# A change to a kernel

A Trainium2 kernel in Tile. Each change is traced through the code before it is run; then its result is given, and at the end why.

## The inputs

From the reference program:

~~~python
D_MODEL = 2048
BATCH = 1
SEQ = 256
DEPTH = 1
MLA_HEADS = 8
MLA_NOPE = 128
MLA_ROPE = 64
MLA_QK = MLA_NOPE + MLA_ROPE
MLA_V = 128
Q_LORA = 512
KV_LORA = 256
ROPE_THETA = 10000.0
Q_BLOCK = 128
ML_HEADS = 8
ML_DQK = 128
ML_DV = 128
ML_CONV = 4
ML_CHUNK = 64
F_BIAS_LO = 3.0
F_BIAS_HI = 6.0
MLA_W = MLA_HEADS * MLA_V
ML_W = ML_HEADS * ML_DV
N_GROUPS = 4
EXP_PER_GROUP = 8
N_EXPERTS = N_GROUPS * EXP_PER_GROUP
TOP_K = 2
D_FF_EXPERT = 512
EPS = 1e-6
IN_SIZES = (Q_LORA, KV_LORA, MLA_ROPE, 2 * ML_HEADS * ML_DQK, ML_HEADS * ML_DV, ML_W, ML_HEADS, ML_HEADS, D_MODEL, D_MODEL)
IN_COLS = Q_LORA + KV_LORA + MLA_ROPE + 2 * ML_HEADS * ML_DQK + ML_HEADS * ML_DV + ML_W + 2 * ML_HEADS + 2 * D_MODEL
kernel_name = "hybrid_mla_mlstm_hmoe_adaln"
~~~

The reference program's inputs, by name, type and shape:

~~~text
x: float32 [1, 256, 2048]
c: float32 [1, 2048]
positions: int32 [1, 256]
w_ada: float32 [1, 2048, 12288]
b_ada: float32 [1, 12288]
norm_mix_g: float32 [1, 2048]
w_in: float32 [1, 2048, 9040]
q_a_norm_g: float32 [1, 512]
w_uq: float32 [1, 512, 1536]
kv_a_norm_g: float32 [1, 256]
w_ukv: float32 [1, 256, 2048]
q_norm_g: float32 [1, 192]
k_norm_g: float32 [1, 192]
conv_w: float32 [1, 4, 2048]
conv_b: float32 [1, 2048]
b_mlstm_gates: float32 [1, 2, 8]
mlstm_norm_g: float32 [1, 1024]
w_proj_a: float32 [1, 1024, 2048]
w_proj_b: float32 [1, 1024, 2048]
w_out: float32 [1, 2048, 2048]
norm_ffn_g: float32 [1, 2048]
w_group: float32 [1, 2048, 4]
b_group: float32 [1, 4]
w_router: float32 [1, 2048, 32]
b_router: float32 [1, 32]
w_gate_e: float32 [1, 32, 2048, 512]
w_up_e: float32 [1, 32, 2048, 512]
w_down_e: float32 [1, 32, 512, 2048]
~~~

## The kernel

This version passes the check below. Parts that the changes do not touch are left out, as marked.

~~~python
from contextlib import ExitStack
import numpy as np
import concourse.bass as bass
import concourse.tile as tile
from concourse import mybir
from concourse._compat import with_exitstack
F32 = mybir.dt.float32
F32R = mybir.dt.float32r
I32 = mybir.dt.int32
U32 = mybir.dt.uint32
AF = mybir.ActivationFunctionType
ALU = mybir.AluOpType
AX = mybir.AxisListType
PSUM = bass.MemoryType.PSUM
P = 128
T = 256
D = 2048
KT = D // P
H = 8
EPS = 1e-6
NE = 32
NEG = -1.0e30
HEAD_QK = 4
A2_BUFS = 40
B2 = 12
SKIP = [1, 1]
AHEAD = 6
ADA_NUM, ADA_DEN = 3, 7
GATE_AHEAD = 4
HEAD_N = 7 + HEAD_QK
def _slots(*spec):
    out, n = {}, 0
    for name, w in spec:
        out[name] = slice(n, n + w)
        n += w
    return out, n
COLS, NCOLS = _slots(("b_ada", 96), ("mix_g", 16), ("qa_g", 4), ("kva_g", 2), ("qn_g", 1), ("qr_g", 1), ("kn_g", 1),
                     ("kr_g", 1), ("conv_w", 64), ("conv_b", 16), ("ml_g", 8), ("ffn_g", 16), ("gate_b", 16),
                     ("route_b", 36), ("inv", 1), ("cond", 16))
CONST, NCONST = _slots(("ident", 128), ("ones", 128), ("ustrict", 128), ("iota1", 128), ("giota", 32), ("eiota", 32),
                       ("ltmask", 32), ("static", 32), ("ecol", 1), ("scol", 1))
MASKS, NMASKS = _slots(("causal", 128), ("mask_st", 384), ("upper", 256), ("rot", 128), ("dup", 128), ("sel8", 64))
DENSE = 0
HEAVY = [("dense", 0), ("dense", 1), ("dense", 2), ("stack", 3, 1), ("stack", 4, 1), ("stack", 5, 1), ("stack", 6, 1)]
LIGHT = [("stack", 15, 4), ("stack", 19, 4), ("stack", 23, 4), ("stack", 27, 4), ("stack", 7, 2), ("stack", 9, 2),
         ("stack", 11, 2), ("stack", 13, 2)]
@with_exitstack
def decoder_layer_kernel(ctx, tc, xT, c, pos, cols_d, const_d, mask_d, w_ada, w_head, w_half, w_blk, w_mlv, w_pa, w_pb, w_out,
                         w_uq, w_ukv, w_rt, w_gu, w_dn, outT, probe=lambda *a: None):
    nc = tc.nc
    act, vec, pe, pool = nc.scalar, nc.vector, nc.tensor, nc.gpsimd
    ctx.enter_context(tc.manual_schedule(engines={mybir.EngineType.SP}))
    keep = ctx.enter_context(tc.tile_pool(name="keep", bufs=1))
    psum = ctx.enter_context(tc.tile_pool(name="psum", bufs=8, space=PSUM))
    big = ctx.enter_context(tc.tile_pool(name="big", bufs=9))
    w4 = ctx.enter_context(tc.tile_pool(name="w4", bufs=3))
    def bank(name):
        return psum.tile([P, 512], F32, name=name, tag="bank")
    def u8(name, dt=F32):
        return big.tile([P, 2048], dt, name=name, tag="u8")
    def flat(x):
        return x.rearrange("p a t -> p (a t)")
    def by2(x):
        return x.rearrange("p (a t) -> p a t", t=T)
    xs = keep.tile([P, KT, T], F32, name="xs")
    cols = keep.tile([P, NCOLS], F32, name="cols")
    const = keep.tile([P, NCONST], F32, name="const")
    mod = keep.tile([P, 96], F32, name="mod")
    gs = keep.tile([P, 2, KT], F32, name="gs")
    bada1 = keep.tile([P, 96], F32, name="bada1")
    epsc = keep.tile([P, 1], F32, name="epsc")
    rstd2 = keep.tile([P, T], F32, name="rstd2")
    lsb = keep.tile([36, T], F32, name="lsb")
    lcol = keep.tile([36, 1], F32, name="lcol")
    lg = keep.tile([P, 2, 40], F32, name="lg")
    def col(name, i=0, n=1, p0=0, p1=P):
        s = COLS[name].start + i
        return cols[p0:p1, s:s + n]
    def con(name, a=0, b=None, p1=P):
        s = CONST[name]
        return const[:p1, s.start + a:(s.stop if b is None else s.start + b)]
    ident, ones = con("ident"), con("ones")
    cond = u8("cond")
# ... lines 84 to 92 left out
    def ada(i):
        raw = u8("raw")
        nc.sync.dma_start(raw, w_ada[i])
        vec.scalar_tensor_tensor(raw, raw, 1.0, cond, op0=ALU.mult, op1=ALU.mult, accum_out=mod[:, i:i + 1])
    def ada_bias(a, b):
        vec.tensor_tensor(mod[:, a:b], mod[:, a:b], col("b_ada", a, b - a), op=ALU.add)
    def ada_gain(which, k0, k1, base, g):
        s = slice(base + k0, base + k1)
        if k1 - k0 == 1:
            vec.tensor_scalar(gs[:, which, k0:k1], mod[:, s], bada1[:, s], col(g, k0), op0=ALU.add, op1=ALU.mult)
        else:
            vec.tensor_tensor(gs[:, which, k0:k1], mod[:, s], bada1[:, s], op=ALU.add)
            vec.tensor_tensor(gs[:, which, k0:k1], gs[:, which, k0:k1], col(g, k0, k1 - k0), op=ALU.mult)
    def rsqrt(out, ssum, n):
        act.activation(out, ssum, AF.Ln, bias=epsc, scale=1.0 / n)
        act.activation(out, out, AF.Exp, scale=-0.5)
    phase_a = ExitStack()
    a1 = phase_a.enter_context(tc.tile_pool(name="a1", bufs=1))
    a2 = phase_a.enter_context(tc.tile_pool(name="a2", bufs=A2_BUFS))
    masks = a1.tile([P, NMASKS], F32, name="masks")
    nc.scalar.dma_start(masks, mask_d)
    def msk(name, a=0, b=None, p1=P):
        s = MASKS[name]
        return masks[:p1, s.start + a:(s.stop if b is None else s.start + b)]
    def t2(name, dt=F32):
        return a2.tile([P, 512], dt, name=name, tag="t2")
    def pair(name, dt=F32):
        return by2(t2(name, dt))
    def split(raw):
        n = raw.shape[-1]
        hi = w4.tile([P, 1024], F32R, name="whi", tag="whi")[:, :n]
        lo = w4.tile([P, 1024], F32R, name="wlo", tag="wlo")[:, :n]
        act.activation(hi, raw, AF.Copy)
        vec.tensor_tensor(lo, raw, hi.bitcast(F32), op=ALU.subtract)
        return hi, lo
    def split_act(src, name):
        hi, lo = pair(name + "h", F32R), pair(name + "l", F32R)
        act.activation(hi, src, AF.Copy)
        vec.tensor_tensor(lo, src, hi.bitcast(F32), op=ALU.subtract)
        return hi, lo
    def mm3(out, wh, wl, xh, xl, first, last):
        pe.matmul(out, wh, xh, start=first, stop=False)
        pe.matmul(out, wh, xl, start=False, stop=False)
        pe.matmul(out, wl, xh, start=False, stop=last)
# ... lines 137 to 149 left out
    def hhk(k):
        return hh[k // 8][:, k % 8]
    def hlk(k):
        return hl[k // 8][:, k % 8]
# ... lines 154 to 158 left out
    def step():
        while side:
            try:
                next(side[0])
                return
            except StopIteration:
                side.pop(0)
    def tick():
        ticks[0] += 1
        step()
        if headless[0] and rest_ada and (ticks[0] * ADA_NUM) // ADA_DEN > ((ticks[0] - 1) * ADA_NUM) // ADA_DEN:
            i = rest_ada.pop(0)
            ada(i)
            ada_done.get(i, lambda: None)()
    def emit():
        w, fn, after = pend.pop(0)
        fn(*w)
        if after:
            after()
        tick()
    def push(raw, fn, after=None):
        pend.append((split(raw), fn, after))
        if len(pend) > 1:
            emit()
    def flush():
        while pend:
            emit()
    def load(src):
        raw = u8("raw")
        nc.sync.dma_start(raw, src)
        return raw
    def push_block(raw, out, kt, xh, xl, after=None):
        for h in range(kt // 8):
            def fn(wh, wl, h=h):
                for k in range(8):
                    n = h * 8 + k
                    s = slice(k * P, (k + 1) * P)
                    mm3(out, wh[:, s], wl[:, s], xh(n), xl(n), n == 0, n == kt - 1)
            push(raw[:, h * 1024:(h + 1) * 1024], fn, after if h == kt // 8 - 1 else None)
    def evac(src, name, gain=None):
        t = t2(name)
        if gain:
            act.activation(t, src, AF.Identity, scale=col(gain))
        else:
            act.activation(t, src, AF.Copy)
        return by2(t)
    def square(src):
        t = t2("sq")
        act.activation(t, src, AF.Square)
        return by2(t)
    hb = [bank("hb") for _ in range((HEAD_N + 1) // 2)]
    hblk = [hb[i // 2][:, (i % 2) * T:(i % 2 + 1) * T] for i in range(HEAD_N)]
    part = {}
    def half_pair(src, half, after):
        raw = load(src[half])
        b = bank("hp")
        for i in range(2):
            push_block(raw[:, i * 1024:(i + 1) * 1024], b[:, i * T:(i + 1) * T], 8, lambda k: hhk(k + 8 * half),
                       lambda k: hlk(k + 8 * half), (lambda: after(b)) if i else None)
# ... lines 218 to 222 left out
                def fn(wh, wl, n0=g * 4 + q * 2):
                    for j in range(2):
                        n = n0 + j
                        k = n + 8 * half
                        ns = slice(j * 512, j * 512 + 512)
                        for tt in range(2):
                            ts = slice(tt * P, (tt + 1) * P)
                            pe.matmul(vb[tt], hhk(k)[:, ts], wh[:, ns], start=n == 0, stop=False)
                            pe.matmul(vb[tt], hlk(k)[:, ts], wh[:, ns], start=False, stop=False)
                            pe.matmul(vb[tt], hhk(k)[:, ts], wl[:, ns], start=False, stop=n == 7)
                push(raw[:, q * 1024:(q + 1) * 1024], fn, (lambda: after(vb)) if g == 1 and q == 1 else None)
            yield
    def keep_part(*keys):
        def after(bs):
            for key, b in zip(keys, bs if isinstance(bs, list) else [bs]):
                part[key] = t2("part")
                act.activation(part[key], b, AF.Copy)
        return after
    def add_part(*keys, then=None):
        def after(bs):
            for key, b in zip(keys, bs if isinstance(bs, list) else [bs]):
                vec.tensor_tensor(part[key], b, part[key], op=ALU.add)
            if then:
                then()
        return after
    def first_halves():
        for i in range(6):
            half_pair(w_half[i], 0, keep_part(("qk", i)))
            yield
        for nh in range(2):
            yield from v_half(nh, 0, keep_part(("v", nh, 0), ("v", nh, 1)))
        for i in range(4):
            half_pair(w_half[6 + i], 0, keep_part(("o", i)))
            yield
    trig = t2("trig")
    cs, sn = trig[:, :T], trig[:, T:]
    def rope_tables():
        pi = a2.tile([P, T], I32, name="pi", tag="t2")
# ... lines 261 to 275 left out
    cq, sqc, ckv, nar, qk = [], [], [], [], [None] * 8
    def conv(i, src):
        if qk[i // 2] is None:
            qk[i // 2] = pair("qk")
        t = qk[i // 2]
        y = t[:, i % 2]
        act.activation(y, src, AF.Identity, bias=col("conv_b", i), scale=col("conv_w", 48 + i))
        for s in (1, 2, 3):
            vec.scalar_tensor_tensor(y[:, s:], src[:, :T - s], col("conv_w", 16 * (3 - s) + i), y[:, s:],
                                     op0=ALU.mult, op1=ALU.add)
        if i % 2:
            act.activation(t, t, AF.Silu)
    def head_out():
        cq.extend(evac(hb[i], "cq") for i in range(2))
        ckv.append(evac(hb[2], "ckv"))
        nar.append(t2("nar"))
        act.activation(nar[0][:, :T], hblk[6], AF.Copy)
        sqc.extend(square(hb[i]) for i in range(3))
        yield
        for i in range(HEAD_QK):
            conv(i, hblk[7 + i])
            yield
        tc.keep_in_program_order(act.activation(trig, trig, AF.Sin))
    def after_head():
        headless[0] = True
        side.extend([head_out(), lora_norm(), k_rope()])
    rope_tables()
    def conv_pair(i):
        for j in range(2):
            conv(HEAD_QK + 2 * i + j, part["qk", i][:, j * T:(j + 1) * T])
            yield
# ... lines 307 to 318 left out
        for i, (src, g, rr) in enumerate(((cq[0], "qa_g", r[:, :T]), (cq[1], "qa_g", r[:, :T]), (ckv[0], "kva_g", r[:, T:]))):
# ... lines 320 to 325 left out
    vv, kro = [], []
    def rope(src, n):
        w = n * T
        rp = bank("rp")
        pe.matmul(rp[:, :w], msk("rot"), flat(src)[:, :w], start=True, stop=True)
        a, b = pair("ra"), pair("rb")
        for dst, s0, tr in ((a, src, cs), (b, by2(rp), sn)):
            vec.tensor_tensor(dst[:, :n], s0[:, :n], tr[:, None, :].to_broadcast([P, n, T]), op=ALU.mult)
        vec.tensor_tensor(a[:, :n], a[:, :n], b[:, :n], op=ALU.add)
        return a
    stat = {}
    SC = 192.0 ** -0.5
    def sel(h):
        return con("ident", h, h + 1, p1=8).to_broadcast([8, P])
    def head_stat(which, pr, sq, extra):
        for h in range(2):
            p0 = 64 * h
# ... lines 343 to 346 left out
        if which not in stat:
# ... lines 348 to 352 left out
    def q_rope(i):
        yield
        qr[i] = rope(qr[i], 2)
        yield
    def q_gemm():
        for ch in (2, 0, 1):
            raw = load(w_uq[ch])
            for half in range(2):
                b = bank("qb")
                def fn(wh, wl, b=b):
                    for j in range(2):
                        for k in range(4):
                            s = slice(j * 512 + k * P, j * 512 + (k + 1) * P)
                            xh, xl = cn[k // 2]
                            mm3(b[:, j * T:(j + 1) * T], wh[:, s], wl[:, s], xh[:, k % 2], xl[:, k % 2], k == 0, k == 3)
                def after(b=b, ch=ch, half=half):
                    s = square(b)
                    if ch == 2:
                        qr[half], sqr[half] = evac(b, "qr", "qr_g"), s
                        side.append(q_rope(half))
                    else:
                        pr = 2 * ch + half
                        qn[pr] = evac(b, "qn", "qn_g")
                        side.append(head_stat("q", pr, s, sqr[pr // 2][:, pr % 2]))
                push(raw[:, half * 1024:(half + 1) * 1024], fn, after)
    def k_rope():
        kb = bank("kb")
        pe.matmul(kb[:, :T], msk("dup", p1=64), nar[0][0:64, :T], start=True, stop=True)
        kd = t2("kd")
        vec.tensor_scalar(kd[:, :T], kb[:, :T], col("kr_g"), None, op0=ALU.mult)
        act.activation(kd[:, T:], kb[:, :T], AF.Square)
        kro.append(None)
        kro.append(kd[:, T:])
        yield
        kro[0] = rope(by2(kd), 1)[:, 0]
        yield
    rq = a1.tile([P, 2, 8], F32, name="rq")
    def qk_scale():
        rows = []
        for which in "qk":
            r = a2.tile([8, T], F32, name="rrow", tag="t2")
# ... lines 394 to 398 left out
        for tt in range(2):
# ... lines 400 to 413 left out
        xh, xl = cn[2]
        raw = load(w_ukv[0])
        for half in range(2):
            bs = [bank("kb") for _ in range(2)]
            def fn(wh, wl, bs=bs):
                for i in range(4):
                    for k in range(2):
                        s = slice(i * 256 + k * P, i * 256 + (k + 1) * P)
                        mm3(bs[i // 2][:, (i % 2) * T:(i % 2 + 1) * T], wh[:, s], wl[:, s], xh[:, k], xl[:, k], k == 0, k == 1)
            def after(bs=bs, half=half):
                for i in range(2):
                    s = square(bs[i])
                    kn[2 * half + i] = evac(bs[i], "kn", "kn_g")
                    side.append(head_stat("k", 2 * half + i, s, kro[1]))
            push(raw[:, half * 1024:(half + 1) * 1024], fn, after)
        raw = load(w_ukv[1])
        for nh in range(2):
            vb = [bank("vb") for _ in range(2)]
            def fn(wh, wl, vb=vb):
                for k in range(2):
                    ns = slice(k * 512, k * 512 + 512)
                    for tt in range(2):
                        ts = slice(tt * P, (tt + 1) * P)
                        pe.matmul(vb[tt], xh[:, k, ts], wh[:, ns], start=k == 0, stop=False)
                        pe.matmul(vb[tt], xl[:, k, ts], wh[:, ns], start=False, stop=False)
                        pe.matmul(vb[tt], xh[:, k, ts], wl[:, ns], start=False, stop=k == 1)
            def after(vb=vb):
                row = []
                for tt in range(2):
                    v = t2("vv")
                    act.activation(v, vb[tt], AF.Copy)
                    row.append(v)
                vv.append(row)
            push(raw[:, nh * 1024:(nh + 1) * 1024], fn, after)
    def vslice(v, st, h):
        return v[h // 4][st][:, (h % 4) * P:(h % 4 + 1) * P]
    oT = [None] * 4
    def score(out, h, ts, ns):
        pr = h // 2
        pe.matmul(out, qn[pr][:, h % 2, ts], kn[pr][:, h % 2, ns], start=True, stop=False)
        pe.matmul(out, qr[pr // 2][:, pr % 2, ts], kr[pr][:, h % 2, ns], start=False, stop=True)
    def softmax(s, h0, nh, w, tt):
        sv = s.rearrange("p (h w) -> p h w", w=w)
        mx = a1.tile([P, 8], F32, name="mx", bufs=4)
        vec.tensor_reduce(mx[:, :nh], sv, axis=AX.X, op=ALU.max)
        vec.scalar_tensor_tensor(mx[:, :nh], mx[:, :nh], -1.0, rq[:, tt, h0:h0 + nh], op0=ALU.mult, op1=ALU.mult)
        for h in range(nh):
            act.activation(sv[:, h], sv[:, h], AF.Exp, bias=mx[:, h:h + 1], scale=rq[:, tt, h0 + h:h0 + h + 1],
                           accum_out=mx[:, 4 + h:5 + h])
        vec.reciprocal(mx[:, 4:4 + nh], mx[:, 4:4 + nh])
        vec.tensor_tensor(sv, sv, mx[:, 4:4 + nh, None].to_broadcast([P, nh, w]), op=ALU.mult)
        return sv
# ... lines 466 to 508 left out
    def ml_v():
        for nh in range(2):
            def then(nh=nh):
                mlv[nh] = [part["v", nh, 0], part["v", nh, 1]]
            for _ in v_half(nh, 1, add_part(("v", nh, 0), ("v", nh, 1), then=then)):
                pass
    ml = {}
    def ml_gates():
        li = a1.tile([P, 2, 8], F32, name="li")
        lf = a1.tile([P, 6, 16], F32, name="lf")
        gb = bank("gb")
        for tt in range(2):
# ... lines 521 to 531 left out
        vec.tensor_scalar(u, e, 1.0, None, op0=ALU.add)
# ... lines 533 to 535 left out
        vec.tensor_tensor(d, d, u, op=ALU.mult)
        vec.tensor_tensor(l, l, d, op=ALU.subtract)
        vec.tensor_scalar(f, f, 0.0, None, op0=ALU.min)
        vec.tensor_tensor(nlf, l, f, op=ALU.subtract)
# ... lines 540 to 555 left out
        acol = a1.tile([P, 2, 8], F32, name="acol")
        vec.tensor_tensor(acol, cb[:, 0:16].rearrange("p (a h) -> p a h", h=8), li, op=ALU.add)
        sc = [a2.tile([8, 384], F32, name=f"sc{i}", tag="t2") for i in range(2)]
# ... lines 559 to 565 left out
        m = a2.tile([8, 384], F32, name="mrow", tag="t2")
        vec.tensor_copy(m[:, 0:T], sc[i][:, P:])
        vec.tensor_copy(m[:, T:], sc[i][:, T:384])
        em = a2.tile([8, T], F32, name="em", tag="t2")
        vec.tensor_tensor(em, ab[:8, 0:T], m[:, 0:T], op=ALU.subtract)
        act.activation(em, em, AF.Exp)
        ml.update(acol=acol, m=m, em=em)
# ... lines 573 to 578 left out
    def ml_heads():
# ... lines 580 to 606 left out
        dn = a2.tile([8, T], F32, name="dn", tag="t2")
# ... lines 608 to 631 left out
    def pick(lst, i):
        return lambda k: lst[k // 2][i][:, k % 2]
    def pair_gemm(srcs, name, after):
        b = bank(name)
        for i in range(2):
            push_block(load(srcs[i]), b[:, i * T:(i + 1) * T], KT, hhk, hlk, (lambda: after(b)) if i else None)
    def proj_gemm(src, x, after):
        raw = load(src)
        b = bank("pjb")
        for i in range(2):
            push_block(raw[:, i * 1024:(i + 1) * 1024], b[:, i * T:(i + 1) * T], 8, pick(x, 0), pick(x, 1),
                       (lambda: after(b)) if i else None)
# ... lines 644 to 647 left out
        raw = u8("raw")[:, :HEAD_N * P]
# ... lines 649 to 656 left out
            def fn(wh, wl, j0=j0, j1=j1, k=k):
                for j in range(j0, j1):
                    s = slice((j - j0) * P, (j - j0 + 1) * P)
                    mm3(hblk[j], wh[:, s], wl[:, s], hhk(k), hlk(k), k == 0 and j % 2 == 0,
                        k == KT - 1 and (j % 2 == 1 or j == HEAD_N - 1))
# ... lines 662 to 665 left out
    for _ in firsts:
# ... lines 667 to 674 left out
    def gate_out(pr):
        def then():
            so[pr] = part["o", pr]
            act.activation(so[pr], so[pr], AF.Sigmoid)
        return add_part(("o", pr), then=then)
# ... lines 680 to 684 left out
    def gate(i):
        store, pr = (mixed, i) if i < 8 else (gated, i - 8)
        def after(b):
            store[pr] = t2("mx")
            act.activation(store[pr], b, AF.Sigmoid)
        pair_gemm([w_blk[2 * i + j] for j in range(2)], "ga", after)
    def proj(i):
        pr = i % 8
        src, w = (oT, w_pa) if i < 8 else (hm, w_pb)
        def after(b):
            t = mixed[pr] if i < 8 else gated[pr]
            vec.tensor_tensor(t, b, t, op=ALU.mult)
            if i >= 8:
                vec.tensor_tensor(t, t, mixed[pr], op=ALU.add)
                mxs[pr] = split_act(by2(t), "mx")
# ... lines 700 to 711 left out
    wr = a1.tile([P, KT * 36], F32, name="wr")
# ... lines 713 to 716 left out
    ahead = []
    def prefetch():
        n = len(ahead)
        ahead.append(load(w_gu[DENSE, n] if n < 8 else w_dn[DENSE, n - 8]))
    def logit(n, xg):
        yield
        pe.matmul(lb[:36, :T + 1], wr[:, n * 36:(n + 1) * 36], xg[:, :T + 1], start=n == 0, stop=n == KT - 1)
    for n in range(KT):
        b = bank("wo")
        def after(b=b, n=n):
            vec.scalar_tensor_tensor(xs[:, n], b[:, :T], mod[:, 32 + n:33 + n], xs[:, n], op0=ALU.mult, op1=ALU.add)
            sq = t2("sq") if n else accs
            act.activation(sq[:, :T], xs[:, n], AF.Square)
            if 0 < n < KT - 1:
                pool.tensor_tensor(accs[:, :T], accs[:, :T], sq[:, :T], op=ALU.add)
            xg = t2("xg")
            vec.tensor_scalar(xg[:, :T], xs[:, n], gs[:, 1, n:n + 1], None, op0=ALU.mult)
            pool.tensor_copy(xg[:, T:T + 1], mod[:, 48 + n:49 + n])
            last[0] = sq
            side.append(logit(n, xg))
        push_block(load(w_out[n]), b[:, :T], KT, pick(mxs, 0), pick(mxs, 1), after)
        if n >= KT - 6:
            prefetch()
    while len(ahead) < AHEAD:
        prefetch()
    flush()
    while rest_ada:
        tick()
    sb2 = bank("ss2")
    pe.matmul(sb2[:, :T], ones, accs[:, :T], start=True, stop=False)
    pe.matmul(sb2[:, :T], ones, last[0][:, :T], start=False, stop=True)
    rsqrt(rstd2, sb2[:, :T], D)
    while side:
        step()
    act.activation(lcol, lb[:36, T:T + 1], AF.Copy)
    vec.tensor_tensor(lsb, lb[:36, :T], rstd2[:36], op=ALU.mult)
    vec.tensor_scalar(lsb, lsb, lcol, None, op0=ALU.add)
    probe("hmh", *[o[0] for o in hm]); probe("hml", *[o[1] for o in hm])
    probe("mxh", *[o[0] for o in mxs]); probe("mxl", *[o[1] for o in mxs])
    probe("mod", mod); probe("x1", xs)
    phase_a.close()
    mo = ctx.enter_context(tc.tile_pool(name="mo", bufs=1, reuse_waits="tile"))
    big2 = ctx.enter_context(tc.tile_pool(name="big2", bufs=7, reuse_waits="tile"))
    b2 = ctx.enter_context(tc.tile_pool(name="b2", bufs=B2, reuse_waits="tile"))
    def s2(name, dt=F32):
        return b2.tile([P, 512], dt, name=name, tag="t2b")
    def v8(name, dt=F32):
        return big2.tile([P, 2048], dt, name=name, tag="u8b")
    turn = [0, 1, 9]
    def fetch(src):
        turn[0] += 1
        raw = v8("rawb") if (turn[0] * turn[1]) // turn[2] > ((turn[0] - 1) * turn[1]) // turn[2] else u8("raw")
        nc.sync.dma_start(raw, src)
        return raw
    def load_gu(e, ch):
        if isinstance(e, int):
            return ahead[ch] if ch < len(ahead) else fetch(w_gu[e, ch])
        return fetch(w_gu[bass.ds(e, 1), ch].rearrange("a p k -> p (a k)"))
    def load_dn(e, ch):
        if isinstance(e, int):
            return ahead[ch + 8] if ch + 8 < len(ahead) else fetch(w_dn[e, ch])
        return fetch(w_dn[bass.ds(e, 1), ch].rearrange("a p k -> p (a k)"))
    def small(name, shape, dt=F32):
        return mo.tile(shape, dt, name=name)
    gh = [v8("gh", F32R).rearrange("p (k t) -> p k t", t=T) for _ in range(2)]
    gl = [v8("gl", F32R).rearrange("p (k t) -> p k t", t=T) for _ in range(2)]
    h2r = [v8("h2r") for _ in range(2)]
    def ghk(k):
        return gh[k // 8][:, k % 8]
    def glk(k):
        return gl[k // 8][:, k % 8]
    def h2_tiles():
        for k in range(KT):
            hp = s2("hp")
            vec.scalar_tensor_tensor(hp[:, :T], xs[:, k], gs[:, 1, k:k + 1], rstd2, op0=ALU.mult, op1=ALU.mult)
            act.activation(hp[:, T:], hp[:, :T], AF.Identity, bias=mod[:, 48 + k:49 + k])
            act.activation(ghk(k), hp[:, :T], AF.Identity, bias=mod[:, 48 + k:49 + k])
            vec.tensor_tensor(glk(k), hp[:, T:], ghk(k).bitcast(F32), op=ALU.subtract)
            if k % 4 == 0:
                rb = [bank("rb") for _ in range(2)]
            for tt in range(2):
                pe.transpose(rb[tt][:, (k % 4) * P:(k % 4 + 1) * P], hp[:, T + tt * P:T + (tt + 1) * P], ident)
            if k % 4 == 3:
                s = slice((k - 3) * P, (k + 1) * P)
                act.activation(h2r[0][:, s], rb[0], AF.Copy)
                vec.tensor_copy(h2r[1][:, s], rb[1])
            yield
    R = {}
    def router():
        tb = bank("tb")
        for tt in range(2):
# ... lines 808 to 818 left out
        for tt in range(2):
# ... lines 820 to 822 left out
        for tt in range(2):
            vec.tensor_scalar(lm[:, tt], con("giota"), f8[:, 0, tt, 0:1], -NEG, op0=ALU.is_equal, op1=ALU.mult)
        vec.scalar_tensor_tensor(lm, lm, NEG, lg[:, :, 8:40], op0=ALU.add, op1=ALU.add)
        for tt in range(2):
# ... lines 827 to 830 left out
        A = small("A", [P, 2, 32])
        cb = small("cb", [P, 2, 32])
        for tt in range(2):
            for j in range(2):
                vec.tensor_scalar(oh[:, j, tt], con("eiota"), f8[:, 1, tt, j:j + 1], None, op0=ALU.is_equal)
        vec.tensor_tensor(A, oh[:, 0], oh[:, 1], op=ALU.add)
        yield
        nb = bank("nb")
        for tt in range(2):
            pe.matmul(nb[:32, 0:32], ones[:, 0:32], A[:, tt], start=tt == 0, stop=tt == 1)
        for tt in range(2):
            pe.matmul(nb[:32, 32:33], A[:, tt], ones[:, 0:1], start=tt == 0, stop=tt == 1)
        cnt = small("cnt", [32, 33])
        rk = small("rk", [32, 64])
        rank = small("rank", [32, 1])
        perm = small("perm", [32, 32])
        vec.tensor_tensor(cnt[:, 0:32], nb[:32, 0:32], con("static", p1=32), op=ALU.add)
        vec.tensor_tensor(cnt[:, 32:33], nb[:32, 32:33], con("scol", p1=32), op=ALU.add)
        vec.scalar_tensor_tensor(rk[:, 0:32], cnt[:, 0:32], cnt[:, 32:33], con("ltmask", p1=32), op0=ALU.is_equal, op1=ALU.mult)
        vec.scalar_tensor_tensor(rk[:, 32:64], cnt[:, 0:32], cnt[:, 32:33], rk[:, 0:32], op0=ALU.is_gt, op1=ALU.add,
                                 accum_out=rank)
        vec.tensor_scalar(perm, con("eiota", p1=32), rank, None, op0=ALU.is_equal)
        yield
        ob = bank("ob")
        pe.matmul(ob[0:1, 0:32], con("ecol", p1=32), perm, start=True, stop=True)
        order = small("order", [1, 32], I32)
        vec.tensor_copy(order, ob[0:1, 0:32])
        R["order"] = order
        yield
        vec.tensor_scalar(sc[:, :, 0:1], m8[:, 0, :, 0:1], -1.0, None, op0=ALU.mult)
        for tt in range(2):
            act.activation(ex[:, tt], lg[:, tt, 0:8], AF.Exp, bias=sc[:, tt, 0:1], accum_out=sc[:, tt, 1:2])
        vec.reciprocal(sc[:, :, 1:2], sc[:, :, 1:2])
        vec.tensor_tensor(sc[:, :, 2:3], m8[:, 1, :, 1:2], m8[:, 1, :, 0:1], op=ALU.subtract)
        act.activation(sc[:, :, 3:4], sc[:, :, 2:3], AF.Exp)
        vec.tensor_scalar(sc[:, :, 4:5], sc[:, :, 3:4], 1.0, None, op0=ALU.add)
# ... lines 867 to 869 left out
        for tt in range(2):
            vec.tensor_scalar(cb[:, tt], oh[:, 0, tt], sc[:, tt, 5:6], None, op0=ALU.mult)
            vec.scalar_tensor_tensor(cb[:, tt], oh[:, 1, tt], sc[:, tt, 6:7], cb[:, tt], op0=ALU.mult, op1=ALU.add)
        probe("comb", cb)
        pb = bank("pb")
        us = con("ustrict")
        pe.matmul(pb[:, 0:32], us, A[:, 0], start=True, stop=True)
        pe.matmul(pb[:, 32:64], ones, A[:, 0], start=True, stop=False)
        pe.matmul(pb[:, 32:64], us, A[:, 1], start=False, stop=True)
        qp = small("qp", [P, 2, 2, 32])
        vec.scalar_tensor_tensor(qp[:, 0], pb[:, 0:64].rearrange("p (a e) -> p a e", e=32), 1.0, A, op0=ALU.add, op1=ALU.mult)
        vec.tensor_copy(qp[:, 1], cb)
        yield
        qT = small("qT", [32, 2, T])
        qb = bank("qb")
        for j in range(2):
            for tt in range(2):
                pe.transpose(qb[:32, j * T + tt * P:j * T + (tt + 1) * P], qp[:, j, tt], ident)
        act.activation(flat(qT), qb[:32], AF.Copy)
        yield
        qs = small("qs", [P, 2, 2, 32])
        sb = bank("sb")
        for j in range(2):
            for tt in range(2):
                o = (j * 2 + tt) * 32
                pe.matmul(sb[:, o:o + 32], qT[:, j, tt * P:(tt + 1) * P], perm, start=True, stop=True)
        vec.tensor_copy(qs, sb[:, 0:128].rearrange("p (j a e) -> p j a e", j=2, a=2))
        R.update(qs=qs, qT=qT, perm=perm)
        yield
    reg = {}
    def expert(r):
        if r not in reg:
            reg[r] = nc.sync.value_load(R["order"][0:1, r:r + 1], min_val=0, max_val=NE - 1)
        return reg[r]
    def accumulate(d, src):
        vec.scalar_tensor_tensor(xs[:, d], src, mod[:, 80 + d:81 + d], xs[:, d], op0=ALU.mult, op1=ALU.add)
    def halves(raw):
        return [split(raw[:, i * 1024:(i + 1) * 1024]) for i in range(2)]
    def ahead1(gen):
        prev = None
        for item in gen:
            if prev is not None:
                yield prev
            prev = item
        yield prev
    def dense(e, weight_sel):
        gb = [bank("gu") for _ in range(4)]
        def gu():
            for ch in range(8):
                raw = load_gu(e(), ch)
                for a in range(2):
                    yield 2 * ch + a, split(raw[:, a * 1024:(a + 1) * 1024])
        for k, (wh, wl) in ahead1(gu()):
            for f in range(4):
                for u in range(2):
                    s = slice(u * 512 + f * P, u * 512 + (f + 1) * P)
                    mm3(gb[f][:, u * T:(u + 1) * T], wh[:, s], wl[:, s], ghk(k), glk(k), k == 0 and u == 0,
                        k == KT - 1 and u == 1)
            yield 0.5
        cw = bank("cw")
        pe.matmul(cw[:, :T], weight_sel(), R["qT"][:, 1], start=True, stop=True)
        wt = s2("wt")
        act.activation(wt[:, :T], cw[:, :T], AF.Copy)
        at = []
        for f2 in range(2):
            t = s2("at")
            for j in range(2):
                dst = t[:, j * T:(j + 1) * T]
                g = gb[2 * f2 + j]
                act.activation(dst, g[:, :T], AF.Silu)
                vec.tensor_tensor(dst, g[:, T:], dst, op=ALU.mult)
                vec.tensor_tensor(dst, dst, wt[:, :T], op=ALU.mult)
            th, tl = s2("ath", F32R), s2("atl", F32R)
            act.activation(th, t, AF.Copy)
            vec.tensor_tensor(tl, t, th.bitcast(F32), op=ALU.subtract)
            at.append((th, tl))
        yield "act"
        def dn():
            for ch in range(4):
                raw = load_dn(e(), ch)
                for a in range(2):
                    yield 2 * ch + a, split(raw[:, a * 1024:(a + 1) * 1024])
        for n, (wh, wl) in ahead1(dn()):
            if n % 2 == 0:
                bs = [bank("dd") for _ in range(2)]
            for d in range(4):
                o = bs[d // 2][:, (d % 2) * T:(d % 2 + 1) * T]
                for j in range(2):
                    f = (n % 2) * 2 + j
                    s = slice(j * 512 + d * P, j * 512 + (d + 1) * P)
                    fs = slice(j * T, (j + 1) * T)
                    mm3(o, wh[:, s], wl[:, s], at[n % 2][0][:, fs], at[n % 2][1][:, fs], f == 0 and d % 2 == 0,
                        f == 3 and d % 2 == 1)
            if n % 2:
                for d in range(4):
                    accumulate(2 * (n - 1) + d, bs[d // 2][:, (d % 2) * T:(d % 2 + 1) * T])
            yield 0.5
    def prep(r0, E):
        C = P // E
        qs = R["qs"]
        G = s2("G")
        gt = [G[:, tt * P:(tt + 1) * P] for tt in range(2)]
        gw = [G[:, T + tt * P:T + (tt + 1) * P] for tt in range(2)]
        for tt in range(2):
# ... lines 974 to 979 left out
        for tt in range(2):
            pe.transpose(cb[:, tt * P:(tt + 1) * P], gw[tt], ident)
        gT = s2("gT", F32R)
        wc = mo.tile([P, 1], F32, name="wc", bufs=3)
        vec.tensor_reduce(wc, cb[:, :T], axis=AX.X, op=ALU.add)
        vec.tensor_scalar(gT[:, :T], cb[:, :T], 0.0, None, op0=ALU.is_gt)
        xg = [u8("xg")] if E > 1 else [v8("xh", F32R), v8("xl", F32R)]
        for q in range(4):
            b = bank("xb")
            for i in range(4):
                k = 4 * q + i
                for tt in range(2):
                    pe.matmul(b[:, i * P:(i + 1) * P], h2r[tt][:, k * P:(k + 1) * P], gt[tt], start=tt == 0, stop=tt == 1)
            s = slice(q * 512, (q + 1) * 512)
            act.activation(xg[0][:, s], b, AF.Copy)
            if E == 1:
                vec.tensor_tensor(xg[1][:, s], b, xg[0][:, s].bitcast(F32), op=ALU.subtract)
        return xg, gT, wc
    def mm_wide(out, xh, xl, wh, wl, first, last):
        pe.matmul(out, xh, wh, start=first, stop=False)
        pe.matmul(out, xl, wh, start=False, stop=False)
        pe.matmul(out, xh, wl, start=False, stop=last)
    pre = {}
    def stack(r0, E):
        C = P // E
        xg, gT, wc = pre[r0]
        es = [expert(r0 + j) for j in range(E)]
        gu = [bank("gu") for _ in range(2)]
        def gu_chunks():
            for ch in range(8):
                raws = [load_gu(e, ch) for e in es]
                for a in range(2):
                    yield 2 * ch + a, ([split(raws[0][:, a * 1024:(a + 1) * 1024])] if E == 1 else
                                       [r[:, a * 1024:(a + 1) * 1024] for r in raws])
        for k, ws in ahead1(gu_chunks()):
            for u in range(2):
                us = slice(u * 512, (u + 1) * 512)
                if E == 1:
                    ks = slice(k * P, (k + 1) * P)
                    mm_wide(gu[u], xg[0][:, ks], xg[1][:, ks], ws[0][0][:, us], ws[0][1][:, us], k == 0, k == KT - 1)
                else:
                    for j in range(E):
                        pe.matmul(gu[u][j * C:(j + 1) * C, :], xg[0][:, k * P + j * C:k * P + (j + 1) * C], ws[j][:, us],
                                  start=k == 0, stop=k == KT - 1)
            yield 0.5 * E
        s = s2("s")
        act.activation(s, gu[0], AF.Silu)
        vec.scalar_tensor_tensor(s, gu[1], wc, s, op0=ALU.mult, op1=ALU.mult)
        yield "act"
        ab = bank("ab")
        for f in range(4):
            pe.transpose(ab[:, f * P:(f + 1) * P], s[:, f * P:(f + 1) * P], ident)
        aT = [s2("aT", F32 if E > 1 else F32R) for _ in range(1 if E > 1 else 2)]
        act.activation(aT[0], ab, AF.Copy)
        if E == 1:
            vec.tensor_tensor(aT[1], ab, aT[0].bitcast(F32), op=ALU.subtract)
        def dn_chunks():
            for ch in range(4):
                raws = [load_dn(e, ch) for e in es]
                yield ch, ([halves(raws[0])] if E == 1 else raws)
        def finish(ch, yb):
            yh, yl = s2("yh", F32R), s2("yl", F32R)
            act.activation(yh, yb, AF.Copy)
            vec.tensor_tensor(yl, yb, yh.bitcast(F32), op=ALU.subtract)
            return ch, yh, yl
        def combine(ch, yh, yl):
            for pr in range(2):
                ob = bank("ob")
                for i in range(2):
                    ds_ = slice((2 * pr + i) * P, (2 * pr + i + 1) * P)
                    o = ob[:, i * T:(i + 1) * T]
                    pe.matmul(o, yh[:, ds_], gT[:, :T], start=True, stop=False)
                    pe.matmul(o, yl[:, ds_], gT[:, :T], start=False, stop=True)
                for i in range(2):
                    accumulate(4 * ch + 2 * pr + i, ob[:, i * T:(i + 1) * T])
        done = None
        for ch, ws in dn_chunks():
            yb = bank("yb")
            for f in range(4):
                fs = slice(f * P, (f + 1) * P)
                if E == 1:
                    wh, wl = ws[0][f // 2]
                    o = slice((f % 2) * 512, (f % 2 + 1) * 512)
                    mm_wide(yb, aT[0][:, fs], aT[1][:, fs], wh[:, o], wl[:, o], f == 0, f == 3)
                else:
                    for j in range(E):
                        pe.matmul(yb[j * C:(j + 1) * C, :], aT[0][:, f * P + j * C:f * P + (j + 1) * C],
                                  ws[j][:, f * 512:(f + 1) * 512], start=f == 0, stop=f == 3)
            if done:
                combine(*done)
            done = finish(ch, yb)
            yield E
        combine(*done)
    route, tiles = router(), h2_tiles()
    first = dense(lambda: DENSE, lambda: con("ident", DENSE, DENSE + 1, p1=32).to_broadcast([32, P]))
    started = 0.0
    probe("h2T", *gh)
    for i in range(max(KT, 8)):
        next(route, None)
        if i < KT:
            next(tiles)
        if i in (0, 1, 2):
            started += next(first)
    def unit(u):
        if u[0] == "dense":
            r = u[1]
            return dense(lambda: expert(r), lambda: R["perm"][:, r:r + 1].to_broadcast([32, P]))
        return stack(u[1], u[2])
    def stream(units, gen=None):
        ready = lambda u: u[0] == "dense" or u[1] in pre
        for i in range(-1 if gen else 0, len(units)):
            if i >= 0:
                if not ready(units[i]):
                    pre[units[i][1]] = prep(*units[i][1:])
                gen = unit(units[i])
            for what in gen:
                if what != "act":
                    yield what
                else:
                    if i + 1 < len(units) and not ready(units[i + 1]):
                        pre[units[i + 1][1]] = prep(*units[i + 1][1:])
                    yield "act"
    heavy, light = stream(HEAVY, first), stream(LIGHT)
    n_heavy, n_light = 12.0 * (1 + len(HEAVY)), 12.0 * sum(u[2] for u in LIGHT)
    streams, total, done = [heavy, light], (n_heavy, n_light), [started, 0.0]
    forced = []
    while any(streams):
        i = forced.pop(0) if forced else int(done[0] / total[0] > done[1] / total[1])
        if not streams[i]:
            i = 1 - i
        got = next(streams[i], None)
        if got == "act":
            forced = [1 - i] * SKIP[i]
        elif got:
            done[i] += got
        else:
            streams[i] = None
    for i in range(4):
        nc.sync.dma_start(outT[:, 4 * i:4 * i + 4], xs[:, 4 * i:4 * i + 4])
_TWO_PI = 2.0 * np.pi
C1 = 6.28125
C2 = float(np.float32(np.floor((_TWO_PI - C1) * 2.0 ** 21) / 2.0 ** 21))
C3 = float(np.float32(_TWO_PI - C1 - C2))
def _constants():
    k = np.zeros((P, NCONST), np.float32)
    m = np.zeros((P, NMASKS), np.float32)
    def put(name, a):
        a = np.asarray(a, np.float32)
        dst, where = (k, CONST) if name in CONST else (m, MASKS)
        dst[:a.shape[0], where[name]] = a
    i = np.arange(P)
    tri = (i[:, None] <= i[None, :]).astype(np.float32)
    caus = np.where(i[None, :] <= i[:, None], 0.0, NEG)
    put("ident", np.eye(P))
    put("ones", np.ones((P, P)))
    put("causal", caus)
    put("mask_st", np.concatenate([caus.T, np.zeros((P, P)), caus.T], 1))
    put("upper", np.concatenate([tri, np.ones((P, P))], 1))
    put("ustrict", i[:, None] < i[None, :])
    rot = np.zeros((P, P))
    for b in (0, 64):
# ... lines 1141 to 1145 left out
    put("sel8", np.tile(np.eye(8).reshape(1, 64), (P, 1)))
    put("iota1", np.tile(i + 1, (P, 1)))
    e = np.arange(NE)
    put("giota", np.tile(e // 8, (P, 1)))
    put("eiota", np.tile(e, (P, 1)))
    put("ltmask", e[None, :] < e[:, None])
    st = np.where(e == DENSE, -1.0e6, 0.0)
    put("static", np.tile(st, (NE, 1)))
# ... lines 1154 to 1156 left out
def _layout(v):
# ... lines 1158 to 1160 left out
    def blocks(w, nb=1):
        k, n = w.shape
        a = w.reshape(k // P, P, n // (P * nb), nb, P).transpose(2, 1, 3, 0, 4)
        return np.ascontiguousarray(a).reshape(n // (P * nb), P, -1)
# ... lines 1165 to 1186 left out
    def put(name, a):
        cols[:, COLS[name]] = a
# ... lines 1189 to 1203 left out
    put("inv", np.tile(inv, 4)[:, None])
# ... lines 1205 to 1225 left out
def kernel(**inputs):
# ... lines 1227 to 1230 left out
    for name, a in _layout(inputs).items():
        a = np.ascontiguousarray(a)
        arrays[f"in_{name}_dram"] = a
        args.append(nc.dram_tensor(f"in_{name}_dram", a.shape, mybir.dt.from_np(a.dtype), kind="ExternalInput").ap())
    args.append(nc.dram_tensor("out_0_dram", (P, KT, T), F32, kind="ExternalOutput").ap())
# ... lines 1236 to 1241 left out
~~~

## The check

Each version is built for the chip and then run in the instruction-level simulator with its race detector on. The run must end, and the outputs must be finite and agree with the reference within bounds. A version can fail by a data race, a semaphore race, a deadlock, NaN or inf, wrong values, a read of memory that it has not written, or a refusal by the build. The simulator fills memory that was never written with NaN and refuses most reads of bytes that still belong to an earlier tile. Tile gives a tile its slot at its first write; tiles of one tag take their slots in the order in which the code first writes them, while other ready work may be reordered; a deadlock over slots is found when the kernel is built.

## Change 1, to the kernel above

~~~diff
--- before.py
+++ after.py
@@ -24,6 +24,8 @@
 A2_BUFS = 40
 B2 = 12
 SKIP = [1, 1]
+RING = 7
+HTURN = [1, 3]
 AHEAD = 6
 ADA_NUM, ADA_DEN = 3, 7
 GATE_AHEAD = 4
@@ -41,9 +43,8 @@
                        ("ltmask", 32), ("static", 32), ("ecol", 1), ("scol", 1))
 MASKS, NMASKS = _slots(("causal", 128), ("mask_st", 384), ("upper", 256), ("rot", 128), ("dup", 128), ("sel8", 64))
 DENSE = 0
-HEAVY = [("dense", 0), ("dense", 1), ("dense", 2), ("stack", 3, 1), ("stack", 4, 1), ("stack", 5, 1), ("stack", 6, 1)]
-LIGHT = [("stack", 15, 4), ("stack", 19, 4), ("stack", 23, 4), ("stack", 27, 4), ("stack", 7, 2), ("stack", 9, 2),
-         ("stack", 11, 2), ("stack", 13, 2)]
+HEAVY = [("dense", 0), ("stack", 1, 1), ("stack", 2, 1)]
+LIGHT = [("stack", r, 4) for r in range(3, 31, 4)]
 @with_exitstack
 def decoder_layer_kernel(ctx, tc, xT, c, pos, cols_d, const_d, mask_d, w_ada, w_head, w_half, w_blk, w_mlv, w_pa, w_pb, w_out,
                          w_uq, w_ukv, w_rt, w_gu, w_dn, outT, probe=lambda *a: None):
@@ -762,20 +763,27 @@
         return b2.tile([P, 512], dt, name=name, tag="t2b")
     def v8(name, dt=F32):
         return big2.tile([P, 2048], dt, name=name, tag="u8b")
-    turn = [0, 1, 9]
+    turn = [0] + HTURN
     def fetch(src):
         turn[0] += 1
         raw = v8("rawb") if (turn[0] * turn[1]) // turn[2] > ((turn[0] - 1) * turn[1]) // turn[2] else u8("raw")
         nc.sync.dma_start(raw, src)
         return raw
-    def load_gu(e, ch):
+    ring = []
+    def fetch_used(src, cond):
+        if len(ring) < RING:
+            ring.append(u8("ring"))
+            nc.sync.dma_start(ring[-1], src)
+            return ring[-1]
+        ring.append(ring.pop(0))
+        nc.sync.dma_start(ring[-1], src, cond=cond)
+        return ring[-1]
+    def load_expert(e, w, ch, cond=None):
         if isinstance(e, int):
-            return ahead[ch] if ch < len(ahead) else fetch(w_gu[e, ch])
-        return fetch(w_gu[bass.ds(e, 1), ch].rearrange("a p k -> p (a k)"))
-    def load_dn(e, ch):
-        if isinstance(e, int):
-            return ahead[ch + 8] if ch + 8 < len(ahead) else fetch(w_dn[e, ch])
-        return fetch(w_dn[bass.ds(e, 1), ch].rearrange("a p k -> p (a k)"))
+            n = ch + (0 if w is w_gu else 8)
+            return ahead[n] if n < len(ahead) else fetch(w[e, ch])
+        src = w[bass.ds(e, 1), ch].rearrange("a p k -> p (a k)")
+        return fetch(src) if cond is None else fetch_used(src, cond)
     def small(name, shape, dt=F32):
         return mo.tile(shape, dt, name=name)
     gh = [v8("gh", F32R).rearrange("p (k t) -> p k t", t=T) for _ in range(2)]
@@ -852,9 +860,10 @@
         vec.tensor_scalar(perm, con("eiota", p1=32), rank, None, op0=ALU.is_equal)
         yield
         ob = bank("ob")
-        pe.matmul(ob[0:1, 0:32], con("ecol", p1=32), perm, start=True, stop=True)
-        order = small("order", [1, 32], I32)
-        vec.tensor_copy(order, ob[0:1, 0:32])
+        pe.matmul(ob[0:1, 0:32], con("ecol", p1=32), perm, start=True, stop=False)
+        pe.matmul(ob[0:1, 32:64], cnt[:, 32:33], perm, start=False, stop=True)
+        order = small("order", [1, 64], I32)
+        vec.tensor_copy(order, ob[0:1, 0:64])
         R["order"] = order
         yield
         vec.tensor_scalar(sc[:, :, 0:1], m8[:, 0, :, 0:1], -1.0, None, op0=ALU.mult)
@@ -896,11 +905,37 @@
         vec.tensor_copy(qs, sb[:, 0:128].rearrange("p (j a e) -> p j a e", j=2, a=2))
         R.update(qs=qs, qT=qT, perm=perm)
         yield
+        over = small("over", [32, 4])
+        permo = small("permo", [32, 32])
+        qo = small("qo", [32, T])
+        cap = over[:, 0:1]
+        vec.tensor_scalar(cap, rank, 3.0, 96.0, op0=ALU.is_lt, op1=ALU.mult)
+        vec.tensor_scalar(over[:, 1:2], rank, 1.0, 128.0, op0=ALU.is_lt, op1=ALU.mult)
+        vec.scalar_tensor_tensor(cap, cap, 32.0, over[:, 1:2], op0=ALU.add, op1=ALU.add)
+        vec.tensor_tensor(over[:, 2:3], cnt[:, 32:33], cap, op=ALU.is_gt)
+        vec.scalar_tensor_tensor(qo, qT[:, 0], cap, qT[:, 1], op0=ALU.is_gt, op1=ALU.mult)
+        lb2 = bank("lb2")
+        pe.matmul(lb2[:32, 64:65], con("ustrict", 0, 32, p1=32), over[:, 2:3], start=True, stop=True)
+        vec.tensor_copy(over[:, 3:4], lb2[:32, 64:65])
+        vec.tensor_scalar(permo, con("eiota", p1=32), over[:, 3:4], over[:, 2:3], op0=ALU.is_equal, op1=ALU.mult)
+        lb3 = bank("lb3")
+        pe.matmul(lb3[0:1, 0:32], con("ecol", p1=32), permo, start=True, stop=False)
+        pe.matmul(lb3[0:1, 32:33], over[:, 2:3], ones[:32, 0:1], start=False, stop=True)
+        spill = small("spill", [1, 33], I32)
+        vec.tensor_copy(spill, lb3[0:1, 0:33])
+        R.update(spill=spill, permo=permo, qo=qo)
+        probe("over", over); probe("cnt", cnt); probe("rank", rank)
+        yield
     reg = {}
     def expert(r):
         if r not in reg:
             reg[r] = nc.sync.value_load(R["order"][0:1, r:r + 1], min_val=0, max_val=NE - 1)
         return reg[r]
+    routed = {}
+    def used(r):
+        if r not in routed:
+            routed[r] = nc.sync.value_load(R["order"][0:1, 32 + r:33 + r], min_val=0, max_val=2 * T) != 0
+        return routed[r]
     def accumulate(d, src):
         vec.scalar_tensor_tensor(xs[:, d], src, mod[:, 80 + d:81 + d], xs[:, d], op0=ALU.mult, op1=ALU.add)
     def halves(raw):
@@ -912,11 +947,12 @@
                 yield prev
             prev = item
         yield prev
-    def dense(e, weight_sel):
+    def dense(e, sel_w, weights, gh, gl):
+        ghk, glk = [lambda k, g=g: g[k // 8][:, k % 8] for g in (gh, gl)]
         gb = [bank("gu") for _ in range(4)]
         def gu():
             for ch in range(8):
-                raw = load_gu(e(), ch)
+                raw = load_expert(e(), w_gu, ch)
                 for a in range(2):
                     yield 2 * ch + a, split(raw[:, a * 1024:(a + 1) * 1024])
         for k, (wh, wl) in ahead1(gu()):
@@ -927,7 +963,7 @@
                         k == KT - 1 and u == 1)
             yield 0.5
         cw = bank("cw")
-        pe.matmul(cw[:, :T], weight_sel(), R["qT"][:, 1], start=True, stop=True)
+        pe.matmul(cw[:, :T], sel_w(), weights(), start=True, stop=True)
         wt = s2("wt")
         act.activation(wt[:, :T], cw[:, :T], AF.Copy)
         at = []
@@ -946,7 +982,7 @@
         yield "act"
         def dn():
             for ch in range(4):
-                raw = load_dn(e(), ch)
+                raw = load_expert(e(), w_dn, ch)
                 for a in range(2):
                     yield 2 * ch + a, split(raw[:, a * 1024:(a + 1) * 1024])
         for n, (wh, wl) in ahead1(dn()):
@@ -1003,15 +1039,15 @@
     def stack(r0, E):
         C = P // E
         xg, gT, wc = pre[r0]
-        es = [expert(r0 + j) for j in range(E)]
+        es = [(expert(r0 + j), used(r0 + j) if E > 1 else None) for j in range(E)]
         gu = [bank("gu") for _ in range(2)]
         def gu_chunks():
             for ch in range(8):
-                raws = [load_gu(e, ch) for e in es]
+                raws = [load_expert(e, w_gu, ch, n) for e, n in es]
                 for a in range(2):
                     yield 2 * ch + a, ([split(raws[0][:, a * 1024:(a + 1) * 1024])] if E == 1 else
                                        [r[:, a * 1024:(a + 1) * 1024] for r in raws])
-        for k, ws in ahead1(gu_chunks()):
+        for k, ws in ahead1(gu_chunks()) if E == 1 else gu_chunks():
             for u in range(2):
                 us = slice(u * 512, (u + 1) * 512)
                 if E == 1:
@@ -1035,7 +1071,7 @@
             vec.tensor_tensor(aT[1], ab, aT[0].bitcast(F32), op=ALU.subtract)
         def dn_chunks():
             for ch in range(4):
-                raws = [load_dn(e, ch) for e in es]
+                raws = [load_expert(e, w_dn, ch, n) for e, n in es]
                 yield ch, ([halves(raws[0])] if E == 1 else raws)
         def finish(ch, yb):
             yh, yl = s2("yh", F32R), s2("yl", F32R)
@@ -1071,19 +1107,20 @@
             yield E
         combine(*done)
     route, tiles = router(), h2_tiles()
-    first = dense(lambda: DENSE, lambda: con("ident", DENSE, DENSE + 1, p1=32).to_broadcast([32, P]))
+    first = dense(lambda: DENSE, lambda: con("ident", DENSE, DENSE + 1, p1=32).to_broadcast([32, P]),
+                  lambda: R["qT"][:, 1], gh, gl)
     started = 0.0
-    probe("h2T", *gh)
     for i in range(max(KT, 8)):
         next(route, None)
         if i < KT:
             next(tiles)
         if i in (0, 1, 2):
             started += next(first)
+    probe("h2T", *gh)
     def unit(u):
         if u[0] == "dense":
             r = u[1]
-            return dense(lambda: expert(r), lambda: R["perm"][:, r:r + 1].to_broadcast([32, P]))
+            return dense(lambda: expert(r), lambda: R["perm"][:, r:r + 1].to_broadcast([32, P]), lambda: R["qT"][:, 1], gh, gl)
         return stack(u[1], u[2])
     def stream(units, gen=None):
         ready = lambda u: u[0] == "dense" or u[1] in pre
@@ -1114,6 +1151,21 @@
             done[i] += got
         else:
             streams[i] = None
+    n_spill = nc.values_load(R["spill"][0:1, 32:33], min_val=0, max_val=NE - 1)
+    with tc.For_i(0, n_spill, 1) as i:
+        e = nc.sync.value_load(R["spill"][0:1, bass.ds(i, 1)], min_val=0, max_val=NE - 1)
+        which = mo.tile([32, P], F32, name="which")
+        vec.tensor_copy(which, R["permo"][:, bass.ds(i, 1)].to_broadcast([32, P]))
+        xh = [v8("gh", F32R).rearrange("p (k t) -> p k t", t=T) for _ in range(2)]
+        xl = [v8("gl", F32R).rearrange("p (k t) -> p k t", t=T) for _ in range(2)]
+        for k in range(KT):
+            tb = bank("tb")
+            for tt in range(2):
+                pe.transpose(tb[:, tt * P:(tt + 1) * P], h2r[tt][:, k * P:(k + 1) * P], ident)
+            act.activation(xh[k // 8][:, k % 8], tb[:, :T], AF.Copy)
+            vec.tensor_tensor(xl[k // 8][:, k % 8], tb[:, :T], xh[k // 8][:, k % 8].bitcast(F32), op=ALU.subtract)
+        for _ in dense(lambda: e, lambda: which, lambda: R["qo"], xh, xl):
+            pass
     for i in range(4):
         nc.sync.dma_start(outT[:, 4 * i:4 * i + 4], xs[:, 4 * i:4 * i + 4])
 _TWO_PI = 2.0 * np.pi
~~~

### Trace

1. Hunks in order.
- `RING = 7`, `HTURN = [1, 3]`.
- HEAVY is rank 0 dense plus ranks 1 and 2 stacked. LIGHT is ranks 3..30 in fours.
- `turn`: every third `fetch` uses tag u8b (`big2`, 7 slots). `fetch_used` holds 7 u8 tiles (`big`, 9 slots) and rewrites them under `cond`.
- `ob` gains columns 32:64; `order` becomes [1,64].
- New router tail: `over`, `permo`, `qo`, `spill`, banks `lb2`, `lb3`.
- `used(r)` reads `order[32+r]`.
- `dense` takes its selector, weights, `gh` and `gl` as arguments.
- `stack` drops `ahead1` for E=4.
- The probe moves.
- New `For_i` over spilled experts: `which`, four u8b tiles, bank `tb`.

2. Does `start=False` add stale data in `ob` or `lb3`? `pe.matmul(ob[0:1, 0:32], ..., start=True, stop=False)` comes first. The Trainium skill, PSUM — Partial Sum Buffer, states that this clears the written-bits of the whole bank in the written quadrant, and that a later matmul overwrites where the bit is clear. Columns 32:64 of quadrant 0 are overwritten with `cnt` permuted to rank order. `lb3[0:1, 32:33]` follows the same pattern. The copies read 0:64 and 0:33, exactly the columns written.

3. Range of `used`. `range(3, 31, 4)` gives 3, 7, …, 27, so r runs 3..30 and columns 35..62 are read. `static` puts -1e6 on DENSE's column, and DENSE ranks last at 31 if `scol` lowers its own count in `cnt[:, 32:33]` in the same way, and column 63 is never loaded. The line filling `scol` is left out. Real counts lie in 0..256, inside `max_val=2 * T`.

4. Capacities. `cap` = 96·(rank<3) + 32 + 128·(rank<1): rank 0 gives 256, ranks 1 and 2 give 128, the rest 32. These equal T for the dense unit and `C = P // E` for E=1 and E=4. `qT[:, 0]` is the 1-based position (`1.0, A, op0=ALU.add, op1=ALU.mult`), so `qo` keeps weights at positions above `cap`. The lines of `prep` that pick positions 1..C are left out. `ustrict[k,m] = k<m` as lhsT makes `over[:, 3:4]` an exclusive prefix count. `permo[e,i]` is 1 when spilled expert e is the i-th one. With spilled experts 5 and 9, `spill[0:2]` = 5, 9 and `spill[32]` = 2. DENSE's lowered count keeps `over[:, 2:3]` at 0, so its row of `qo` is never selected. All operands start at partition 0, in fp32 but for the I32 `spill`, and each `over` column is written before its read.

5. Is a ring tile overwritten while still needed? Chunk 0 takes tiles 0–3 and chunk 1 takes 4, 5, 6, 0. Chunk 2 takes 1–4. The reuse distance is 7, so the four tiles of one chunk are distinct. With `ahead1`, chunk 1's load into tile 0 would be traced before the k=1 matmuls that read it. `ahead1(gu_chunks()) if E == 1 else gu_chunks()` removes that: k=0 and k=1 are traced first, giving a write-after-read edge on the same tile. `dn_chunks` has no look-ahead. The 48 loads per unit only rotate the phase.

6. Skipped loads. The first seven loads have no `cond` and fill all 2048 columns of each tile, so a skipped load leaves finite weights of another expert in the same tile. An expert with count 0 has zeros in its column of `qs`. Its `gw` slots, `wc` and `gT` are zero if `prep` builds them from `qs`, and those lines are left out. Finite values times zero add nothing. How `cond=` treats the completion increment of a skipped DMA, the Trainium skill does not say.

7. Slots of u8 at the start. Three `next(first)` steps trace splits k=0..3, which free `ahead[0]` and `ahead[1]` and leave four live. Totals are 48 and 336. 1.5/48 > 0 selects light until its count passes 10.5, which is k=0..5. `xg` plus ring 0–3 brings the count to 9, and ring 4 finds no slot. Is that a cycle? Release of `ahead[2..4]` needs splits k=4..9 and dense matmuls up to k=6 (`w4` has 3 slots per tag). Their DMAs were issued in phase A, the four `gb` banks were first written at k=0, and light does not use `whi`/`wlo`. Only SP is pinned by `manual_schedule`. This work is ready and may run ahead, so ring 4–6 get their slots. The count is then 7 + `xg` + `ahead[5]` = 9.

8. u8 in steady state. One slot is left for heavy `raw`. Chunk 6 (turn 1) waits for `ahead[5]`, and chunk 7 (turn 2) for both splits of chunk 6, which are traced before it. The next `xg` is written at "act", after the last gu matmul of the old one. The count stays at or below 9 through the last unit.

9. u8b. `gh`, `gl` and `h2r` take 6 slots and `rawb` takes the seventh at turns 3, 6, …. `prep(1, 1)` runs at "act" of rank 0, after the last read of `gh` and `gl`. `h2r` stays live into the loop. Inside the loop 2 + 4 + 1 = 7, with `xh`/`xl` first written before any `rawb`.

10. PSUM. In the router phase `gb` 4 + `rb` 2 + `lb2` + `lb3` is at most 8, and `lb2` is freed by its copy. In the loop each `tb` is read by ACT, then DVE, ordered by the data dependence on `xh`. After that come `gb` 4, `cw` and `dd` 2, at most 7.

11. SBUF bytes per partition. `keep` is 23488 as printed; `big` 73728; `w4` 24576; `big2` 57344; `b2` 24576; sum 203712. The Trainium skill, SBUF — State Buffer, gives about 208 KiB usable, leaving about 9,100 bytes. Printed old `mo` tiles, padded to 32, total 4384. New tiles add 128 + 32 + 128 + 1024 + 160 + 512 = 1984, giving 6368. That leaves about 2,750 for the tiles whose declarations are left out, such as `lm`, `oh`, `f8`, `m8`, `sc` and `ex`. Their uses suggest about 1200 to 1300 bytes. The total fits narrowly.

12. Loop body. `e` is a register, so `load_expert` takes `fetch` with all 12 chunks. `h2r[tt][:, k*P:(k+1)*P]` transposes back to feature-major, k=0 into `xh[0][:, 0]` and k=15 into `xh[1][:, 7]`. `which` is fully written each trip, and `which`ᵀ·`qo` gives the spilled weights per token. With zero trips `xs` is untouched. With more trips only the overflow is added. For `used`, SP loads 28 more values, each used inside one unit only. The register limit, `values_load`, and `For_i` under `manual_schedule` are builder matters that the printed lines do not settle.

13. Weighing. No printed line gives a fault that is certain. The possible ones, in order of meeting, are a build refusal (space margin near 1.5 KB, registers, `cond`, the dynamic loop), a slot deadlock if the reordering of step 7 does not happen, and semaphore handling of skipped DMAs. The riskiest new access is the conditional rewrite of ring tile 0. It is closed by the unconditional first fill under `if len(ring) < RING` and by the dropped `ahead1`. The forecast is a pass.

Verdict before the run: it passes the check (chance of passing: 62 in 100).

### Result

The version passed the check.

## Why change 1 passed

A near version read memory that it had not written, or went out of bounds:

~~~text
RuntimeError: Attempt to read data for sbuf tensor rawb_11112 (id: 1268) accessed memory that's potentially conflicting with
  - rawb_10809 (line 764, id: 1242)
~~~

From that version to this one (the hunks that bear on the fault; 8 others are left out):

~~~diff
--- before.py
+++ after.py
@@ -25,4 +25,6 @@
 B2 = 12
 SKIP = [1, 1]
+RING = 7
+HTURN = [1, 3]
 AHEAD = 6
 ADA_NUM, ADA_DEN = 3, 7
@@ -763,18 +764,25 @@
     def v8(name, dt=F32):
         return big2.tile([P, 2048], dt, name=name, tag="u8b")
-    turn = [0, 1, 9]
-    def fetch(src, cond=None):
+    turn = [0] + HTURN
+    def fetch(src):
         turn[0] += 1
         raw = v8("rawb") if (turn[0] * turn[1]) // turn[2] > ((turn[0] - 1) * turn[1]) // turn[2] else u8("raw")
-        nc.sync.dma_start(raw, src, cond=cond)
+        nc.sync.dma_start(raw, src)
         return raw
-    def load_gu(e, ch, cond=None):
+    ring = []
+    def fetch_used(src, cond):
+        if len(ring) < RING:
+            ring.append(u8("ring"))
+            nc.sync.dma_start(ring[-1], src)
+            return ring[-1]
+        ring.append(ring.pop(0))
+        nc.sync.dma_start(ring[-1], src, cond=cond)
+        return ring[-1]
+    def load_expert(e, w, ch, cond=None):
         if isinstance(e, int):
-            return ahead[ch] if ch < len(ahead) else fetch(w_gu[e, ch])
-        return fetch(w_gu[bass.ds(e, 1), ch].rearrange("a p k -> p (a k)"), cond)
-    def load_dn(e, ch, cond=None):
-        if isinstance(e, int):
-            return ahead[ch + 8] if ch + 8 < len(ahead) else fetch(w_dn[e, ch])
-        return fetch(w_dn[bass.ds(e, 1), ch].rearrange("a p k -> p (a k)"), cond)
+            n = ch + (0 if w is w_gu else 8)
+            return ahead[n] if n < len(ahead) else fetch(w[e, ch])
+        src = w[bass.ds(e, 1), ch].rearrange("a p k -> p (a k)")
+        return fetch(src) if cond is None else fetch_used(src, cond)
     def small(name, shape, dt=F32):
         return mo.tile(shape, dt, name=name)
@@ -953,5 +983,5 @@
         def dn():
             for ch in range(4):
-                raw = load_dn(e(), ch)
+                raw = load_expert(e(), w_dn, ch)
                 for a in range(2):
                     yield 2 * ch + a, split(raw[:, a * 1024:(a + 1) * 1024])
@@ -1010,13 +1040,13 @@
         C = P // E
         xg, gT, wc = pre[r0]
-        es = [(expert(r0 + j), used(r0 + j)) for j in range(E)]
+        es = [(expert(r0 + j), used(r0 + j) if E > 1 else None) for j in range(E)]
         gu = [bank("gu") for _ in range(2)]
         def gu_chunks():
             for ch in range(8):
-                raws = [load_gu(e, ch, n) for e, n in es]
+                raws = [load_expert(e, w_gu, ch, n) for e, n in es]
                 for a in range(2):
                     yield 2 * ch + a, ([split(raws[0][:, a * 1024:(a + 1) * 1024])] if E == 1 else
                                        [r[:, a * 1024:(a + 1) * 1024] for r in raws])
-        for k, ws in ahead1(gu_chunks()):
+        for k, ws in ahead1(gu_chunks()) if E == 1 else gu_chunks():
             for u in range(2):
                 us = slice(u * 512, (u + 1) * 512)
~~~

The risky place is the load that may be skipped. In the near version `fetch(src, cond=None)` took a new tile on every call, `v8("rawb")` or `u8("raw")`, and filled it only by `nc.sync.dma_start(raw, src, cond=cond)`. With `used(r)` false, nothing wrote that tile, and the stacked unit still read it, through `split` or the `pe.matmul` on `ws[j]`. The message shows this: a read of `rawb_11112` met bytes of `rawb_10809`, an earlier `rawb` tile, likely the previous holder of its `u8b` slot. The reading instruction is not named. The rule comes from the check: most reads of bytes that still belong to an earlier tile are refused.

This version never gives `cond` a new tile. `fetch(src)` has no `cond`, and E=1 units pass `None`. `fetch_used` creates 7 tiles under `if len(ring) < RING`, fills each with no `cond`, and afterwards rewrites only those tiles, so a skipped load leaves bytes written under the same name. `ahead1(gu_chunks()) if E == 1 else gu_chunks()` keeps chunk 1's load into ring tile 0 behind the k=1 matmuls that read chunk 0. The stale weights are finite and must meet zero routing weights, built in left-out lines of `prep`. A skipped DMA on the chip is not run.

The trace in hindsight. Step 6 decided it, with step 5: the first seven loads carry no `cond`, the guard the near version lacked. Steps 3, 4 and 6 rested on left-out lines (`scol`, `prep`), step 11 on guessed sizes of `lm`, `oh`, `f8`, `m8`, `sc` and `ex`, step 12 on the builder. The pass settles that the space fits, that the build accepts `cond`, the registers and `For_i`, that the slot waits of step 7 form no cycle, and that conditional loads raise no semaphore race in the simulator. Whether the spill loop ran any trip is not shown.

To carry over. When a change makes a DMA conditional, check that its destination is a tile already filled without condition under the same name, not a new pool tile. If that tile is then reused in a ring, check that every reader of the old contents is traced before the next load into it.
